# A change to a kernel

A Trainium2 kernel in Tile. Each change is traced through the code before it is run; then its result is given, and at the end why.

## The inputs

From the reference program:

~~~python
D_MODEL = 1024
BATCH = 1
SEQ = 512
DEPTH = 1
CHUNK = 64
MIX_A_WIDTH = D_MODEL // 2
MIX_B_WIDTH = D_MODEL - MIX_A_WIDTH
A_GROUPS = 8
A_GROUP_DIM = MIX_A_WIDTH // A_GROUPS
A_BLOCK = 128
B_HEADS = 8
B_HEAD_DIM = MIX_B_WIDTH // B_HEADS
B_LEFT_CHUNKS = 8
B_BAND = (B_LEFT_CHUNKS + 1) * CHUNK
REL_CLIP = 128
PEER_HEADS = 8
PEER_NKEYS = 128
PEER_EXPERTS = PEER_NKEYS * PEER_NKEYS
PEER_QDIM = 256
PEER_HALF = PEER_QDIM // 2
PEER_TOPK = 16
PEER_TOKEN_BLOCK = 128
IN_COLS = 2 * MIX_A_WIDTH + 3 * MIX_B_WIDTH
EPS = 1e-6
NEG_INF = -1e30
kernel_name = "hybrid_gmlp_chunkattn_peer_block"
_drawn_inputs = setup_inputs
def setup_inputs(seed: int = 0) -> dict:
    key = jax.random.key(seed)
    ks = jax.random.split(key, 16)
    f32 = jnp.float32
    nrm = lambda k, shape, sc: jax.random.normal(k, shape, f32) * sc
    return {
        "x": nrm(ks[0], (BATCH, SEQ, D_MODEL), 1.0),
        "ln_mix_g": 1.0 + nrm(ks[1], (DEPTH, D_MODEL), 0.02),
        "w_in": nrm(ks[2], (DEPTH, D_MODEL, IN_COLS), D_MODEL ** -0.5),
        "gmlp_norm_g": 1.0 + nrm(ks[3], (DEPTH, MIX_A_WIDTH), 0.02),
        "gmlp_w_s": nrm(ks[4], (DEPTH, A_GROUPS, A_BLOCK, A_BLOCK), A_BLOCK ** -0.5),
        "gmlp_b_s": 1.0 + nrm(ks[5], (DEPTH, A_GROUPS, A_BLOCK), 0.1),
        "q_norm_g": 1.0 + nrm(ks[6], (DEPTH, B_HEAD_DIM), 0.02),
        "k_norm_g": 1.0 + nrm(ks[7], (DEPTH, B_HEAD_DIM), 0.02),
        "rel_bias": nrm(ks[8], (DEPTH, B_HEADS, 2 * REL_CLIP + 1), 0.1),
        "w_out": nrm(ks[9], (DEPTH, D_MODEL, D_MODEL), D_MODEL ** -0.5),
        "ln_ffn_g": 1.0 + nrm(ks[10], (DEPTH, D_MODEL), 0.02),
        "peer_w_query": nrm(ks[11], (DEPTH, D_MODEL, PEER_HEADS * PEER_QDIM), D_MODEL ** -0.5),
        "peer_sub_keys": nrm(ks[12], (DEPTH, PEER_HEADS, 2, PEER_NKEYS, PEER_HALF), PEER_HALF ** -0.5),
        "peer_u": nrm(ks[13], (DEPTH, PEER_EXPERTS, D_MODEL), D_MODEL ** -0.5),
        "peer_v": nrm(ks[14], (DEPTH, PEER_EXPERTS, D_MODEL), 0.1),
    }
def setup_inputs(seed=0):
    import zlib
    import numpy as np
    out = dict(_drawn_inputs(seed))
    spreads = {}
    factors = {'ln_mix_g': 3.742,
     'gmlp_norm_g': 23.152,
     'q_norm_g': 8.0,
     'k_norm_g': 8.0,
     'rel_bias': 23.138,
     'ln_ffn_g': 64.0,
     'gmlp_b_s': 3.573}
    for name, (base, spread) in spreads.items():
        noise = np.random.default_rng([zlib.crc32(name.encode()), seed]).standard_normal(out[name].shape)
        drawn = base * np.exp(spread * noise) if base else spread * noise
        out[name] = __import__('jax').numpy.asarray(drawn.astype(out[name].dtype))
    for name, factor in factors.items():
        out[name] = (out[name] * factor).astype(out[name].dtype)
    return out
~~~

## The kernel

This version passes the check below. Parts that the changes do not touch are left out, as marked.

~~~python
import itertools
from contextlib import ExitStack
import concourse.bass as bass
import concourse.tile as tile
from concourse import mybir
from concourse.masks import make_identity
F32 = mybir.dt.float32
F32R = mybir.dt.float32r
BF16 = mybir.dt.bfloat16
I32 = mybir.dt.int32
U32 = mybir.dt.uint32
AF = mybir.ActivationFunctionType
ALU = mybir.AluOpType
AX = mybir.AxisListType
PSUM = bass.MemoryType.PSUM
DRAM = bass.MemoryType.DRAM
P = 128
D = 1024
S = 512
TT = S // P
KT = D // P
WA = 512
HB = 8
NH = 8
TOPK = 16
NK = 128
CH = 256
CW = 512
EPS = 1e-6
LOW = -3.0e38
NPAIR = [TOPK // (i + 1) for i in range(TOPK)]
NCAND = sum(NPAIR)
POFF = [sum(NPAIR[:i]) for i in range(TOPK)]
ROWS = [(i, NPAIR.index(n) + NPAIR.count(n)) for i, n in enumerate(NPAIR) if NPAIR.index(n) == i]
GT = 1
UX = 64
ND = TT - GT
T0 = GT * P
NDT = ND * P
NDU = NDT - UX
HS = NH * TOPK // 2
NB = 128
BC = 2
NCHK = NB // BC
ORDER = [*range(GT, TT), *range(GT)]
LAG = 3
RAW = 3
HI = 5
LO = 5
ROW = 4
ROWE = 4
LAGE = 2
BRIDGE = 8
LATE = 2
EARLY = 4
LEAD = 2
ON_ACT = 3
SOON = 38
PIECES = 2
AHEAD = 22
LAST = 3
SOME = 14
FILL = 1
DELAY = 6
SLACK = 4
PRIO = 400
PARTS = 4
ROUTE = 4
GB = 8
TC = 8
TG = 16
NG = NDT // TG
def bcast_rows(ap, n):
    return bass.AP(tensor=ap.tensor, offset=ap.offset, ap=[[0, P], [1, n]])
def hybrid_block(tc, x, ln1, w_in, gng, wsT, bsb, qkg, bias, w_out, ln2, wq, skT, uT, ud, vd, out):
    nc = tc.nc
    ctx = ExitStack()
    with ctx:
        const = ctx.enter_context(tc.tile_pool(name="const", bufs=1))
        wst = ctx.enter_context(tc.tile_pool(name="wst", bufs=2))
        ps_u = ctx.enter_context(tc.tile_pool(name="ps_u", bufs=2, space=PSUM))
        psa_ctx = ExitStack()
        ps_a = psa_ctx.enter_context(tc.tile_pool(name="ps_a", bufs=6, space=PSUM))
        dram = ctx.enter_context(tc.tile_pool(name="dram", bufs=1, space=DRAM))
        def pu():
            return ps_u.tile([P, 512], F32, name="pu", tag="pu")
        def pa():
            return ps_a.tile([P, 512], F32, name="pa", tag="pa")
        def big(tag, dt, bufs):
            return wst.tile([P, 1024], dt, name=tag, tag=tag, bufs=bufs)
        ident = const.tile([P, P], F32, name="ident")
        make_identity(nc, ident)
        iota_k = const.tile([P, P], F32, name="iota_k")
        nc.gpsimd.iota(iota_k, pattern=[[1, P]], base=0, channel_multiplier=0,
                       allow_small_or_imprecise_dtypes=True)
        def load_split(src, eng=nc.vector, **dims):
            raw = big("raw", F32, RAW)
            hi = big("hi", F32R, HI)
            lo = big("lo", F32R, LO)
            fold = (lambda v: v.rearrange("p (a b) -> p a b", **dims)) if dims else (lambda v: v)
            nc.sync.dma_start(fold(raw), src)
            nc.scalar.activation(hi, raw, AF.Copy)
            eng.tensor_tensor(lo, raw, hi.bitcast(F32), op=ALU.subtract)
            return fold(hi), fold(lo)
        def chunk_of(w, c, ch=CH, eng=nc.vector):
            n = 1024 // ch
            parts = [load_split(w[j * n * P:(j + 1) * n * P, c * ch:(c + 1) * ch]
                                .rearrange("(k p) n -> p k n", p=P), eng, b=ch) for j in range(KT // n)]
            def at(k, cols=slice(0, ch)):
                return tuple(v[:, k % n, cols] for v in parts[k // n])
            return at
        def mm3(ps, lh, rh, first, last):
            nc.tensor.matmul(ps, lh[0], rh[0], start=first, stop=False)
            nc.tensor.matmul(ps, lh[0], rh[1], start=False, stop=False)
            nc.tensor.matmul(ps, lh[1], rh[0], start=False, stop=last)
        def rms_scale(pool, ss, n, w):
            r = pool.tile([P, w], F32, name="rstd", tag=f"rstd{w}", bufs=2)
            nc.vector.tensor_scalar(r, ss, 1.0 / n, EPS, op0=ALU.mult, op1=ALU.add)
            nc.scalar.activation(r, r, AF.Sqrt)
            nc.vector.reciprocal(r, r)
            return r
        def norm_transposed(pool, tiles, gain, hi, lo, ts_=range(TT)):
            xs = {}
            for t in ts_:
                ss = pool.tile([P, 1], F32, name="ss", tag="ss", bufs=4)
                junk = pool.tile([P, D], BF16, name="junk", tag="junk", bufs=2)
                nc.scalar.activation(junk, tiles[t], AF.Square, accum_out=ss)
                r = rms_scale(pool, ss, D, 1)
                xt = pool.tile([P, D], F32, name="xs", tag="xs", bufs=4)
                nc.vector.scalar_tensor_tensor(xt, tiles[t], r, gain, op0=ALU.mult, op1=ALU.mult)
                xs[t] = xt
                for j in range(2):
                    ps = pa()
                    for k in range(4):
                        nc.tensor.transpose(ps[:, k * P:(k + 1) * P], xt[:, (4 * j + k) * P:(4 * j + k + 1) * P],
                                            ident)
                    to = (slice(None), slice(4 * j, 4 * j + 4), slice(t * P, (t + 1) * P))
                    pv = ps.rearrange("p (k t) -> p k t", t=P)
                    nc.scalar.copy(hi[to], pv)
                    nc.vector.tensor_tensor(lo[to], pv, hi[to].bitcast(F32), op=ALU.subtract)
            return xs
        x_r = x.rearrange("(t p) d -> t p d", p=P)
        out_r = out.rearrange("(t p) d -> t p d", p=P)
        xn_ctx = ExitStack()
        xn = xn_ctx.enter_context(tc.tile_pool(name="xn", bufs=1))
        xh = xn.tile([P, KT, S], F32R, name="xh", tag="xh", bufs=1)
        xl = xn.tile([P, KT, S], F32R, name="xl", tag="xl", bufs=1)
        xm_ctx = ExitStack()
        xm = xm_ctx.enter_context(tc.tile_pool(name="xm", bufs=1))
        mh = xm.tile([P, KT, S], F32R, name="mh")
        ml = xm.tile([P, KT, S], F32R, name="ml")
        pre_ctx = ExitStack()
        pre = pre_ctx.enter_context(tc.tile_pool(name="pre", bufs=1))
        qkT = pre.tile([P, 8, S], F32, name="qkT")
        v_sb = [pre.tile([P, WA], F32, name=f"v_sb{t}") for t in range(TT)]
        vn = [pre.tile([P, WA], F32, name=f"vn{t}") for t in range(TT)]
        ugT = pre.tile([P, 4, S], F32, name="ugT")
        def token_major(lh, ll, w, evac, by_tile=False):
            if by_tile:
                for t in by_tile:
                    ps = pu()
                    tok = slice(t * P, (t + 1) * P)
                    for k in range(KT):
                        mm3(ps, (lh[:, k, tok], ll[:, k, tok]), w(k), k == 0, k == KT - 1)
                    evac(t, ps)
# ... lines 166 to 173 left out
        with tc.tile_pool(name="prea", bufs=1) as prea:
            warm = prea.tile([P, 1], F32, name="warm")
            nc.vector.memset(warm, 1.0)
            nc.scalar.activation(warm, warm, AF.Sqrt)
            g1 = prea.tile([P, D], F32, name="g1")
            x_t = []
            for t in range(TT):
                xt = prea.tile([P, D], F32, name="x_t", tag="xq", bufs=4)
# ... lines 182 to 190 left out
            qkgt = const.tile([P, 2], F32, name="qkgt")
# ... lines 192 to 194 left out
            qk = [prea.tile([P, D], F32, name="qk", tag="xq", bufs=4) for t in range(TT)]
# ... lines 196 to 199 left out
            for t in range(TT):
                sq = prea.tile([P, D], F32, name="sq", tag="xs", bufs=4)
                nc.scalar.activation(sq, qk[t], AF.Square)
                ss = prea.tile([P, 16], F32, name="ssh", tag="ssh", bufs=2)
                nc.vector.reduce_sum(ss, sq.rearrange("p (h d) -> p h d", d=64), axis=AX.X)
                r = rms_scale(prea, ss, 64, 16)
                qn = prea.tile([P, D], F32, name="qn", tag="xs", bufs=4)
# ... lines 207 to 222 left out
        with tc.tile_pool(name="preb", bufs=1) as preb:
            wst_t = preb.tile([P, 8, P], F32, name="wst_t")
            nc.sync.dma_start(wst_t, wsT)
            nc.gpsimd.memset(wst_t[64:128, :, 0:64], 0.0)
            bst = preb.tile([P, 4, P], F32, name="bst")
            nc.sync.dma_start(bst, bsb)
            gngt = preb.tile([P, WA], F32, name="gngt")
            nc.gpsimd.dma_start(gngt, bcast_rows(gng, WA))
            def rows_of(h):
                return slice((h % 2) * 64, (h % 2) * 64 + 64)
            bts, sts, pes, pTs, pvs = [], {}, {}, {}, {}
            for h in range(HB):
                bt = preb.tile([P, S], F32, name=f"bt{h}")
# ... lines 236 to 238 left out
            def scores(t, hs):
                if hs[0] == 0:
                    sts[t] = preb.tile([P, 2, HB], F32, name="st", tag="st", bufs=2)
# ... lines 242 to 251 left out
            def weights(t, h, ps):
                st = sts[t]
                nk = (t + 1) * P
                sc = preb.tile([P, S], F32, name="sc", tag="sc", bufs=2)
                nc.vector.tensor_tensor_reduce(sc[:, :nk], ps[:, :nk], bts[h][:, S - nk:], -1.0, -LOW,
                                               op0=ALU.add, op1=ALU.min, accum_out=st[:, 0, h:h + 1])
                pe = preb.tile([P, S], F32, name="pe", tag="pe", bufs=2 * LAG + 1)
                nc.scalar.activation(pe[:, :nk], sc[:, :nk], AF.Exp, scale=-1.0, bias=st[:, 0, h:h + 1],
                                     accum_out=st[:, 1, h:h + 1])
                nc.vector.reciprocal(st[:, 1, h:h + 1], st[:, 1, h:h + 1])
                nc.vector.tensor_scalar(pe[:, :nk], pe[:, :nk], st[:, 1, h:h + 1], None, op0=ALU.mult)
                pes[t, h] = pe
            def transposed(t, h):
                pe = pes.pop((t, h))
                nk = (t + 1) * P
                pt = pu()
                for j in range(t + 1):
                    nc.tensor.transpose(pt[:, j * P:(j + 1) * P], pe[:, j * P:(j + 1) * P], ident)
                pT = preb.tile([P, S], F32, name="pT", tag="pT", bufs=3)
                nc.scalar.copy(pT[:, :nk], pt[:, :nk])
                pTs[t, h] = pT
            def values(t, hs):
                if hs[0] == 0:
                    pvs[t] = pa()
                pv = pvs[t]
                pair = slice(hs[0] // 2 * P, (hs[0] // 2 + 1) * P)
                pTh = [pTs.pop((t, h)) for h in hs]
                for j in range(t + 1):
                    for h, pT in zip(hs, pTh):
                        nc.tensor.matmul(pv[rows_of(h), pair], v_sb[j][:, h * 64:(h + 1) * 64],
                                         pT[:, j * P:(j + 1) * P], start=j == 0, stop=j == t)
            def mixed(t):
                to = (slice(None), slice(4, 8), slice(t * P, (t + 1) * P))
                pv = pvs.pop(t).rearrange("p (k t) -> p k t", t=P)
                nc.scalar.copy(mh[to], pv)
                nc.vector.tensor_tensor(ml[to], pv, mh[to].bitcast(F32), op=ALU.subtract)
            def gate_values():
                token_major(xh, xl, chunk_of(w_in, WA // CW, CW),
                            lambda t, ps: nc.vector.tensor_copy(vn[t], ps))
                for t in range(TT):
                    nc.scalar.activation(vn[t], vn[t], AF.Gelu_apprx_tanh)
                for t in range(TT):
                    ss = preb.tile([P, 1], F32, name="ss", tag="ss", bufs=4)
                    junk = preb.tile([P, WA], BF16, name="junk", tag="junk", bufs=2)
                    nc.scalar.activation(junk, vn[t], AF.Square, accum_out=ss)
                    r = rms_scale(preb, ss, WA, 1)
                    nc.vector.scalar_tensor_tensor(vn[t], vn[t], r, gngt, op0=ALU.mult, op1=ALU.mult)
            def gated():
                for c in range(2):
                    w = chunk_of(w_in, c)
                    for m in range(2):
                        ps = pa()
                        for k in range(KT):
                            mm3(ps, w(k, slice(m * P, (m + 1) * P)), (xh[:, k, :], xl[:, k, :]),
                                k == 0, k == KT - 1)
                            if k % 4 == 3:
                                if k == KT - 1:
                                    nc.vector.tensor_copy(ugT[:, 2 * c + m, :], ps)
                                yield
            def spatial():
                for t in range(TT):
                    ps = pa()
                    for g in range(8):
                        nc.tensor.matmul(ps[(g % 2) * 64:(g % 2) * 64 + 64, (g // 2) * P:(g // 2 + 1) * P],
                                         vn[t][:, g * 64:(g + 1) * 64], wst_t[:, g, :], start=True, stop=True)
                    nc.vector.tensor_tensor(vn[t].rearrange("p (g i) -> p g i", i=P),
                                            ps.rearrange("p (g i) -> p g i", i=P), bst, op=ALU.add)
                    yield
            def gated_values():
                nc.scalar.activation(ugT, ugT, AF.Gelu_apprx_tanh)
                for t in range(TT):
                    tok = slice(t * P, (t + 1) * P)
                    a = vn[t].rearrange("p (g i) -> p g i", i=P)
                    nc.vector.tensor_tensor(a, a, ugT[:, :, tok], op=ALU.mult)
                    nc.scalar.activation(mh[:, 0:4, tok], a, AF.Copy)
                    nc.vector.tensor_tensor(ml[:, 0:4, tok], a, mh[:, 0:4, tok].bitcast(F32), op=ALU.subtract)
# ... lines 328 to 349 left out
        xbp = ctx.enter_context(tc.tile_pool(name="xbp", bufs=1, side="right"))
        xch = xbp.tile([P, KT, NDU], F32R, name="xch")
        xcl = xbp.tile([P, KT, NDU], F32R, name="xcl")
        xbh = xn.tile([P, KT, S], F32R, name="xbh", tag="xh", bufs=1)
        xbl = xn.tile([P, KT, S], F32R, name="xbl", tag="xl", bufs=1)
        x2d = dram.tile([TT, P, D], F32, name="x2d")
        xbd = dram.tile([2, P, D], F32, name="xbd")
        with tc.tile_pool(name="prec", bufs=1) as preb:
            g2row = preb.tile([P, D], F32, name="g2row")
            nc.gpsimd.dma_start(g2row, bcast_rows(ln2, D))
            x2 = []
            for t in range(TT):
                xt = preb.tile([P, D], F32, name="x2", tag="x2", bufs=TT)
                nc.sync.dma_start(xt, x_r[t])
                x2.append(xt)
            def residual(c):
                cs = slice(c * CW, (c + 1) * CW)
                return lambda t, ps: nc.vector.tensor_tensor(x2[t][:, cs], x2[t][:, cs], ps, op=ALU.add)
# ... lines 368 to 377 left out
        ps_x = ctx.enter_context(tc.tile_pool(name="ps_x", bufs=1, space=PSUM))
        ps_a = ctx.enter_context(tc.tile_pool(name="ps_b", bufs=4, space=PSUM))
        def px():
            return ps_x.tile([P, D], F32, name="px", tag="px")
        rt = ctx.enter_context(tc.tile_pool(name="rt", bufs=1, side="right"))
        eidx = rt.tile([P, TT, NH * TOPK], F32, name="eidx")
        gate = rt.tile([P, TT, NH * TOPK], F32, name="gate")
        eint = rt.tile([P, NH * TOPK], I32, name="eint")
        hw = rt.tile([P, NH * TOPK], F32, name="hw")
        actp = ctx.enter_context(tc.tile_pool(name="actp", bufs=1, side="right"))
        acts = {}
        gat_ctx = ExitStack()
        gat = gat_ctx.enter_context(tc.tile_pool(name="gat", bufs=1, side="right"))
        xbu = px()
        row = gat.tile([P, D], F32, name="rowe", tag="rowe", bufs=ROWE)
# ... lines 393 to 396 left out
        eu = gat.tile([P, HS], F32, name="eu")
        eui = gat.tile([P, HS], I32, name="eui")
        du = gat.tile([P, HS], F32, name="du")
        dots = gat.tile([P, NH // 2, 2, TOPK], F32, name="dots")
        early, issued = [], []
        def gather_early(n):
            rows = []
            for j in early[:n]:
                row = gat.tile([P, D], F32, name="rowe", tag="rowe", bufs=ROWE)
                nc.gpsimd.indirect_dma_start(out=row, out_offset=None, in_=ud,
                                             in_offset=bass.IndirectOffsetOnAxis(ap=eui[:, j:j + 1], axis=0))
                rows.append((j, row))
            del early[:n]
            issued.append(rows)
        def dots_early(lag):
            while len(issued) > lag:
                for j, row in issued.pop(0):
                    nc.vector.scalar_tensor_tensor(row, row, 1.0, xbu, op0=ALU.mult, op1=ALU.mult,
                                                   accum_out=du[:, j:j + 1])
        def indices_early(h):
            js = slice(h // 2 * TOPK, (h // 2 + 1) * TOPK)
            nc.gpsimd.dma_start(eu[0:P - UX, js], eidx[P - UX:P, TT - 1, (h + 1) * TOPK:(h + 2) * TOPK])
            nc.scalar.copy(eu[P - UX:P, js], eidx[P - UX:P, TT - 1, h * TOPK:(h + 1) * TOPK])
        def ready_early(h):
            js = slice(h // 2 * TOPK, (h // 2 + 1) * TOPK)
            nc.scalar.copy(eui[:, js], eu[:, js])
            early.extend(range(js.start, js.stop))
        def weights_early(part):
            own = slice(P - UX, P)
            d = du.rearrange("p (a k) -> p a k", k=TOPK)
            if part == 0:
                nc.vector.tensor_copy(dots[own, :, 0, :], d[own])
                nc.gpsimd.dma_start(dots[own, :, 1, :], d[0:P - UX])
            else:
                nc.scalar.activation(dots[own], dots[own], AF.Gelu_apprx_tanh)
                nc.vector.tensor_tensor(gate[own, TT - 1, :], gate[own, TT - 1, :],
                                        dots[own].rearrange("p a b k -> p (a b k)"), op=ALU.mult)
        ready, begun, more = [], [], []
        def split_tile(i, eng):
            c, b = divmod(i, BC)
            if b == 0:
                slot = c % (AHEAD + 1)
                acts[c] = (actp if slot < SOME else more[0]).tile([P, BC, NDU], F32, name="act", tag=f"act{slot}")
            ready.append((c, b, load_split(uT[i], eng, b=P)))
        def multiply_tile(whole=False):
            c, b, (hi, lo) = ready.pop(0)
            ps = pu()
            for k in range(KT):
                x2 = (xbh[:, k, T0:T0 + NDU], xbl[:, k, T0:T0 + NDU]) if whole else (xch[:, k, :], xcl[:, k, :])
                mm3(ps[:, :NDU], (hi[:, k, :], lo[:, k, :]), x2, k == 0, k == KT - 1)
            begun.append((c, b, ps))
        def activate_tile():
            c, b, ps = begun.pop(0)
            nc.scalar.activation(acts[c][:, b, :], ps[:, :NDU], AF.Gelu_apprx_tanh)
        def first_products(i, n, eng=nc.vector, whole=False):
            for j in range(i, i + n):
                split_tile(j, eng)
                multiply_tile(whole)
                activate_tile()
                yield
        bits = rt.tile([P, 6], U32, name="bits")
        for i in range(6):
            nc.vector.memset(bits[:, i:i + 1], 1 << i)
        routing = ExitStack()
        rq = routing.enter_context(tc.tile_pool(name="rq", bufs=1))
        sd = dram.tile([NH, P, LATE, 2 * NK], F32, name="sd")
        def top16(val, pos, src, scratch):
            nc.vector.max(val[:, 0:8], src)
            nc.vector.max_index(pos[:, 0:8], val[:, 0:8], src)
            nc.vector.match_replace(scratch, val[:, 0:8], src, LOW)
            nc.vector.max(val[:, 8:16], scratch)
            nc.vector.max_index(pos[:, 8:16], val[:, 8:16], scratch)
        def keys(pool, n):
            return (pool.tile([P, 2, n, 2, TOPK], F32, name="top", tag="top", bufs=2),
                    pool.tile([P, n, 2, TOPK], U32, name="pos", tag="pos", bufs=2))
        def best_keys(pool, top, pos, u, p2, src):
            rep = pool.tile([P, NK], F32, name="rep", tag="rep", bufs=2)
            top16(top[:, 0, u, p2, :], pos[:, u, p2, :], src, rep)
        def pairs(pool, top, pos, n):
            nc.scalar.activation(top[:, 1, :, 0, :], pos[:, :, 0, :], AF.Copy, scale=float(NK))
            nc.scalar.copy(top[:, 1, :, 1, :], pos[:, :, 1, :])
            cand = pool.tile([P, 2, n, NCAND], F32, name="cand", tag="cand", bufs=2)
            a = top.rearrange("p a t q r -> p (a t) q r")
            c = cand.rearrange("p a t n -> p (a t) n")
            for i, j in ROWS:
                m, w = j - i, NPAIR[i]
                full = [P, 2 * n, m, w]
                nc.vector.tensor_tensor(c[:, :, POFF[i]:POFF[i] + m * w].rearrange("p c (m n) -> p c m n", n=w),
                                        a[:, :, 1, None, 0:w].to_broadcast(full),
                                        a[:, :, 0, i:j, None].to_broadcast(full), op=ALU.add)
            return cand
        def choose(pool, cand, n, best, to, mask, tree):
            nc.gpsimd.tensor_copy(tree, cand[:, 1, :, None, 0:32].to_broadcast([P, n, TOPK, 32]))
            bpos = pool.tile([P, n, TOPK], U32, name="bpos", tag="bpos", bufs=2)
            for t in range(n):
                rep = pool.tile([P, NCAND], F32, name="rep2", tag="rep2", bufs=2)
                top16(best(t), bpos[:, t, :], cand[:, 0, t, :], rep)
                yield
            nc.vector.tensor_tensor(mask.rearrange("p (l n) -> p l n", l=6),
                                    bpos.rearrange("p t k -> p (t k)")[:, None, :]
                                    .to_broadcast([P, 6, n * TOPK]),
                                    bits[:, :, None].to_broadcast([P, 6, n * TOPK]), op=ALU.bitwise_and)
            mask = mask.rearrange("p (l t k) -> p l t k", t=n, k=TOPK)
            for i in reversed(range(6)):
                if i == 5:
                    m = NCAND - 32
                    other = cand[:, 1, :, None, 32:NCAND].to_broadcast([P, n, TOPK, m])
                else:
                    m = 1 << i
                    other = tree[:, :, :, m:2 * m]
                nc.vector.copy_predicated(tree[:, :, :, 0:m],
                                          mask[:, i, :, :, None].to_broadcast([P, n, TOPK, m]), other)
                if i % 2 == 1:
                    yield
            nc.vector.tensor_copy(to, tree[:, :, :, 0])
            yield
        def softmax(pool, best, n):
            full = [P, n, TOPK]
            ex = pool.tile(full, F32, name="ex")
            nc.vector.tensor_tensor(ex, best, best[:, :, 0:1].to_broadcast(full), op=ALU.subtract)
            nc.scalar.activation(ex, ex, AF.Exp)
            zs = pool.tile([P, n], F32, name="zs")
            nc.vector.reduce_sum(zs, ex, axis=AX.X)
            nc.vector.reciprocal(zs, zs)
            nc.vector.tensor_tensor(best, ex, zs[:, :, None].to_broadcast(full), op=ALU.mult)
        NOW = TT - LATE
        def candidates(h, top, pos):
            w = chunk_of(wq, h, eng=nc.gpsimd)
            skt = rq.tile([P, 2, NK], F32, name="skt", tag="skt", bufs=2)
            nc.sync.dma_start(skt, skT[:, 2 * h:2 * h + 2, :])
            qts = []
            for p2 in range(2):
                ps = pa()
                for k in range(KT):
                    mm3(ps, w(k, slice(p2 * P, (p2 + 1) * P)), (xbh[:, k, :], xbl[:, k, :]),
                        k == 0, k == KT - 1)
                qt = rq.tile([P, S], F32, name="qt", tag="qt", bufs=2)
                nc.scalar.copy(qt, ps)
                qts.append(qt)
            fill = first_products((len(acts)) * BC, FILL * BC, nc.gpsimd, True)
            next(fill, None)
            dots_early(1)
            gather_early(EARLY)
            late = rq.tile([P, LATE, 2, NK], F32, name="late", tag="late", bufs=2)
            for p2 in range(2):
                sp = pa()
                for t in range(TT):
                    nc.tensor.matmul(sp[:, t * P:(t + 1) * P], qts[p2][:, t * P:(t + 1) * P],
                                     skt[:, p2, :], start=True, stop=True)
                sv = sp.rearrange("p (t n) -> p t n", n=NK)
                sc = rq.tile([P, NOW, NK], F32, name="scr", tag="scr", bufs=2)
                nc.scalar.copy(sc, sv[:, LATE:, :])
                nc.scalar.copy(late[:, :, p2, :], sv[:, 0:LATE, :])
                for t in range(NOW):
                    best_keys(rq, top, pos, h % 2 * NOW + t, p2, sc[:, t, :])
            nc.scalar.dma_start(sd[h], late.rearrange("p t a n -> p t (a n)"))
            for _ in fill:
                pass
        def heads_of(x, t, h, n):
            return x[:, t, h * TOPK:(h + n) * TOPK].rearrange("p (h k) -> p h k", k=TOPK)
        def choose_now(h, cand):
            n = 2 * NOW
            mask = pa()[:, 0:6 * n * TOPK].bitcast(U32)
            tree = rq.tile([P, n, TOPK, 32], F32, name="tree", tag="tree", bufs=1)
            js = slice(h * TOPK, (h + 2) * TOPK)
            for _ in choose(rq, cand, n, lambda u: heads_of(gate, LATE + u % NOW, h, 2)[:, u // NOW, :],
                            eidx[:, LATE:, js].rearrange("p t (h k) -> p h t k", k=TOPK), mask, tree):
                pass
        def route_late(pool, t, b, tree_of, sums=True):
            n = NH // PARTS
            sc = pool.tile([P, n, 2, NK], F32, name="scl", tag="scl", bufs=1)
            nc.sync.dma_start(sc.rearrange("p h a n -> p h (a n)"),
                              sd[b * n:(b + 1) * n, :, t, :].rearrange("h p a -> p h a"))
            top, pos = keys(pool, n)
            for h in range(n):
                for p2 in range(2):
                    best_keys(pool, top, pos, h, p2, sc[:, h, p2, :])
                    yield
            cand = pairs(pool, top, pos, n)
            yield
            mask = pool.tile([P, 6 * n * TOPK], U32, name="mask", tag="mask", bufs=1)
            best = heads_of(gate, t, b * n, n)
            yield from choose(pool, cand, n, lambda u: best[:, u, :], heads_of(eidx, t, b * n, n), mask,
                              tree_of().rearrange("p (h k m) -> p h k m", h=n, k=TOPK))
            if sums:
                softmax(pool, best, n)
        for _ in first_products(0, BC, nc.vector, True):
            pass
        cands, top, pos = None, None, None
        for h in range(NH + 1):
            if h > 2 and h % 2 == 1:
                ready_early(h - 3)
            dots_early(1)
            gather_early(EARLY)
            if h % 2 == 0 and h > 0:
                cands = pairs(rq, top, pos, 2 * NOW)
            if h < NH:
                if h % 2 == 0:
                    top, pos = keys(rq, 2 * NOW)
                candidates(h, top, pos)
            else:
                for _ in first_products(len(acts) * BC, BRIDGE, nc.gpsimd, True):
                    pass
            if h % 2 == 0 and h > 0:
                choose_now(h - 2, cands)
                indices_early(h - 2)
            if h == 4:
                nc.gpsimd.tensor_copy(xch, xbh[:, :, T0:T0 + NDU])
                nc.gpsimd.tensor_copy(xcl, xbl[:, :, T0:T0 + NDU])
        softmax(rq, gate[:, LATE:, :].rearrange("p t (h k) -> p (t h) k", k=TOPK), NOW * NH)
        ready_early(NH - 2)
        routing.close()
        xn_ctx.close()
        gd = dram.tile([NB // GB, P, NG, GB * TG], F32, name="gd")
        more.append(ctx.enter_context(tc.tile_pool(name="more", bufs=1)))
        gp_ctx = ExitStack()
        gp = gp_ctx.enter_context(tc.tile_pool(name="gp", bufs=1))
        def indices_of(t):
            ei = gp.tile([P, NH * TOPK], I32, name="ei", tag="ei", bufs=1)
            ii = gp.tile([P, 2, NH * TOPK], I32, name="ii", tag="ii", bufs=1)
            ff = gp.tile([P, 2, NH * TOPK], F32, name="ff", tag="ff", bufs=2)
            nc.scalar.copy(ei, eidx[:, t, :])
            nc.vector.tensor_scalar(ii[:, 0, :], ei, 7, None, op0=ALU.logical_shift_right)
            nc.vector.tensor_scalar(ii[:, 1, :], ei, NK - 1, None, op0=ALU.bitwise_and)
            nc.scalar.copy(ff, ii)
            return ff
        def gates_of(t, ff):
            ps = pa()
            nc.tensor.transpose(ps[:, 0:P], ff[:, 0, :], ident)
            nc.tensor.transpose(ps[:, P:2 * P], ff[:, 1, :], ident)
            nc.tensor.transpose(ps[:, 2 * P:3 * P], gate[:, t, :], ident)
            it = ps[:, 0:2 * P].rearrange("p (a t) -> p a t", a=2)
            gt = gp.tile([P, P], F32, name="gt", tag="gt", bufs=2)
            nc.scalar.copy(gt, ps[:, 2 * P:3 * P])
            ni = gp.tile([P, P], F32, name="ni", tag="ni", bufs=2)
            nc.scalar.activation(ni, ps[:, 0:P], AF.Copy, scale=-1.0)
            return it, ni, gt
        def second_one_hot(g, c):
            it, ni, gt = g
            ts_ = slice(c * TC, (c + 1) * TC)
            full = [P, TC, P]
            bm = gp.tile([P, TC, P], F32, name="bm", tag="bm", bufs=LEAD + 1)
            nc.vector.tensor_tensor(bm, iota_k[:, None, :].to_broadcast(full),
                                    it[:, 1, ts_, None].to_broadcast(full), op=ALU.is_equal)
            nc.gpsimd.tensor_tensor(bm, bm, gt[:, ts_, None].to_broadcast(full), op=ALU.mult)
            return bm
        def first_one_hot(g, c, on_act):
            it, ni, gt = g
            ts_ = slice(c * TC, (c + 1) * TC)
            full = [P, TC, P]
            am = gp.tile([P, TC, P], F32, name="am", tag="am", bufs=LEAD + 1)
            if on_act:
                for i in range(TC):
                    nc.scalar.activation(am[:, i, :], iota_k, AF.Abs, bias=ni[:, c * TC + i:c * TC + i + 1])
                nc.scalar.activation(am, am, AF.Relu, scale=-1.0, bias=1.0)
            else:
                nc.vector.tensor_tensor(am, iota_k[:, None, :].to_broadcast(full),
                                        it[:, 0, ts_, None].to_broadcast(full), op=ALU.is_equal)
            return am
        def products(am, bm, c, st):
            for q in range(TC // 4):
                ps = pa()
                for i in range(4):
                    nc.tensor.matmul(ps[:, i * P:(i + 1) * P], am[:, 4 * q + i, :], bm[:, 4 * q + i, :],
                                     start=True, stop=True)
                t0 = (c * TC + 4 * q) % TG
                nc.scalar.copy(st[:, :, t0:t0 + 4], ps.rearrange("p (t b) -> p b t", b=NB))
        def store(at, st):
            n = ((at[0] - GT) * P + at[1] * TC) // TG
            nc.scalar.dma_start(gd[:, :, n, :].rearrange("q p f -> p q f"),
                                st.rearrange("p (q b) t -> p q (b t)", b=GB))
        order = [(t, c) for t, cs in ((TT - 2, range(P // TC)), (TT - 1, range((P - UX) // TC)),
                                      (GT, range(P // TC)), (TT - 1, range((P - UX) // TC, P // TC))) for c in cs]
        steps = len(order)
        late = [i for i, at in enumerate(order) if at[0] == GT][0]
        own = steps - UX // TC
        bms, ams, gs, ff = {}, {}, {}, {}
        i0 = len(acts) * BC
        split = i0
        def split_next(eng=nc.gpsimd):
            nonlocal split
            if split < AHEAD * BC:
                split_tile(split, eng)
                split += 1
        def route_rest():
            for b in range(PARTS):
                yield from route_late(gp, GT, b, lambda: gat.tile([P, D], F32, name="tree", tag="rowe", bufs=ROWE),
                                      False)
            softmax(gp, heads_of(gate, GT, 0, NH), NH)
        engines = {getattr(mybir.EngineType, e) for e in ("PE", "DVE", "Activation", "Pool")}
        rest = route_rest()
        with tc.manual_schedule(engines=engines):
            ff[TT - 2] = indices_of(TT - 2)
            split_next()
            gs[TT - 2] = gates_of(TT - 2, ff.pop(TT - 2))
            split_next()
            for n in range(steps + LEAD):
                if n < steps:
                    t, c = order[n]
                    bms[n] = second_one_hot(gs[t], c)
                if n >= LEAD:
                    m = n - LEAD
                    c = order[m][1]
                    if c * TC % TG == 0:
                        st, at = gp.tile([P, NB, TG], F32, name="gst", tag="gst", bufs=2), order[m]
                    products(ams.pop(m), bms.pop(m), c, st)
                    if (c + 1) * TC % TG == 0:
                        store(at, st)
                while begun:
                    activate_tile()
                if n < steps:
                    t, c = order[n]
                    ams[n] = first_one_hot(gs[t], c, n % ON_ACT == 1 and n < steps - 4)
                dots_early(LAGE)
                for _ in range(PIECES):
                    next(rest, None)
                if n < steps:
                    gather_early((len(early) + max(0, SOON - n) - 1) // max(1, SOON - n))
                if n == P // TC - 4:
                    ff[TT - 1] = indices_of(TT - 1)
                if n == P // TC - 2:
                    gs[TT - 1] = gates_of(TT - 1, ff[TT - 1])
                if n == late - 4:
                    for _ in rest:
                        pass
                    ff[GT] = indices_of(GT)
                if n == late - 2:
                    gs[GT] = gates_of(GT, ff.pop(GT))
                if n == own - 7:
                    dots_early(0)
                    weights_early(0)
                if n == own - 4:
                    weights_early(1)
                if n == own - 2:
                    gs[TT - 1] = gates_of(TT - 1, ff.pop(TT - 1))
                here = (AHEAD * BC - i0 - LAST * BC) * (n + 1) // steps
                while split - len(ready) - i0 < min(here, AHEAD * BC - i0 - LAST * BC):
                    multiply_tile()
                    split_next()
            while ready:
                multiply_tile()
                split_next(nc.vector)
                if len(begun) > 1:
                    activate_tile()
            while begun:
                activate_tile()
        gp_ctx.close()
        gat_ctx.close()
        ep = ctx.enter_context(tc.tile_pool(name="ep", bufs=1))
        xb0 = ep.tile([P, D], F32, name="xb0")
        nc.sync.dma_start(xb0, xbd[0])
        acc0 = ep.tile([P, D], F32, name="acc0")
        nc.sync.dma_start(acc0, x2d[0])
        def route_gathered(b):
            for _ in route_late(ep, 0, b, lambda: ep.tile([P, D], F32, name="tree", tag="row", bufs=ROW)):
                pass
            hs = slice(b * NH // PARTS * TOPK, (b + 1) * NH // PARTS * TOPK)
            nc.scalar.copy(eint[:, hs], eidx[:, 0, hs])
        def gather_u(j):
            row = ep.tile([P, D], F32, name="row", tag="row", bufs=ROW)
            nc.gpsimd.indirect_dma_start(out=row, out_offset=None, in_=ud,
                                         in_offset=bass.IndirectOffsetOnAxis(ap=eint[:, j:j + 1], axis=0))
            nc.vector.scalar_tensor_tensor(row, row, 1.0, xb0, op0=ALU.mult, op1=ALU.mult,
                                           accum_out=hw[:, j:j + 1])
            if j % TOPK == TOPK - 1:
                hs = slice(j + 1 - TOPK, j + 1)
                nc.scalar.activation(hw[:, hs], hw[:, hs], AF.Gelu_apprx_tanh)
                nc.vector.tensor_tensor(hw[:, hs], hw[:, hs], gate[:, 0, hs], op=ALU.mult)
        def gather_v(j):
            row = ep.tile([P, D], F32, name="row", tag="row", bufs=ROW)
            nc.gpsimd.indirect_dma_start(out=row, out_offset=None, in_=vd,
                                         in_offset=bass.IndirectOffsetOnAxis(ap=eint[:, j:j + 1], axis=0))
            nc.vector.scalar_tensor_tensor(acc0, row, hw[:, j:j + 1], acc0, op0=ALU.mult, op1=ALU.add)
        gathers = []
        for h in range(NH + 1):
            for j in range(TOPK):
                if h < NH:
                    gathers.append((gather_u, h * TOPK + j))
                if h > 0:
                    gathers.append((gather_v, (h - 1) * TOPK + j))
        def gather_some(n):
            for _ in range(min(n, len(gathers))):
                f, j = gathers.pop(0)
                f(j)
        acx = px()
        accs = [[acx[:, 0:512], acx[:, 512:]]] + [[pa() for _ in range(2)] for _ in range(ND - 1)]
        gcs = {}
        def second_product(c):
            if (c * BC) % GB == 0:
                gc = ep.tile([P, NG, GB, TG], F32, name="gc", tag="gc", bufs=2)
# ... lines 787 to 792 left out
            wh = ep.tile([P, BC, NDT], F32R, name="wh", tag="wh", bufs=2)
            wl = ep.tile([P, BC, NDT], F32R, name="wl", tag="wl", bufs=2)
# ... lines 795 to 822 left out
        with tc.manual_schedule(engines={mybir.EngineType.PE}):
# ... lines 824 to 837 left out
        for t in range(ND):
            res = ep.tile([P, D], F32, name="res", tag="row", bufs=ROW)
# ... lines 840 to 844 left out
def layouts(inputs):
# ... lines 846 to 849 left out
    a = {
# ... lines 851 to 857 left out
        "qkg": np.stack([np.tile(f["q_norm_g"][0], 2), np.tile(f["k_norm_g"][0], 2)], axis=1),
# ... lines 859 to 868 left out
def kernel(**inputs):
# ... lines 870 to 873 left out
    for name, a in layouts(inputs).items():
        arrays[f"in_{name}"] = a
        args.append(nc.dram_tensor(f"in_{name}", a.shape, mybir.dt.from_np(a.dtype), kind="ExternalInput").ap())
    args.append(nc.dram_tensor("out_0", (S, D), F32, kind="ExternalOutput").ap())
# ... lines 878 to 882 left out
~~~

## The check

Each version is built for the chip and then run in the instruction-level simulator with its race detector on. The run must end, and the outputs must be finite and agree with the reference within bounds. A version can fail by a data race, a semaphore race, a deadlock, NaN or inf, wrong values, a read of memory that it has not written, or a refusal by the build. The simulator fills memory that was never written with NaN and refuses most reads of bytes that still belong to an earlier tile. Tile gives a tile its slot at its first write; tiles of one tag take their slots in the order in which the code first writes them, while other ready work may be reordered; a deadlock over slots is found when the kernel is built. The race detector takes semaphore waits and drains, with what follows from them, as order. Queue order serves between TensorE's matmuls and transposes, except in the row-tile case below; on another engine it does not order a compute instruction's write after an earlier compute instruction's read, whatever the distance. It also counts as data races, when nothing orders them, two engines on one PSUM bank and 32-partition quadrant, reads included; two matmuls from different row tiles of one tiling mode into one bank and quadrant; and two Pool instructions in which different Q7 cores both read or both write the same 16 partitions, the cores being counted from each operand's start partition. A wait on an engine's compute instruction covers its earlier compute instructions. Most reads of SBUF or PSUM bytes last written under another tensor's name are refused, padding included.

## Change 1, to the kernel above

~~~diff
--- before.py
+++ after.py
@@ -49,18 +49,18 @@
 LO = 5
 ROW = 4
 ROWE = 4
-LAGE = 2
-BRIDGE = 8
+LAGE = 1
+BRIDGE = 9
 LATE = 2
-EARLY = 4
+EARLY = 2
+HALF = 3
 LEAD = 2
 ON_ACT = 3
 SOON = 38
 PIECES = 2
-AHEAD = 22
+AHEAD = 21
 LAST = 3
 SOME = 14
-FILL = 1
 DELAY = 6
 SLACK = 4
 PRIO = 400
@@ -520,48 +520,48 @@
             nc.vector.reciprocal(zs, zs)
             nc.vector.tensor_tensor(best, ex, zs[:, :, None].to_broadcast(full), op=ALU.mult)
         NOW = TT - LATE
-        def candidates(h, top, pos):
-            w = chunk_of(wq, h, eng=nc.gpsimd)
-            skt = rq.tile([P, 2, NK], F32, name="skt", tag="skt", bufs=2)
-            nc.sync.dma_start(skt, skT[:, 2 * h:2 * h + 2, :])
-            qts = []
-            for p2 in range(2):
-                ps = pa()
-                for k in range(KT):
-                    mm3(ps, w(k, slice(p2 * P, (p2 + 1) * P)), (xbh[:, k, :], xbl[:, k, :]),
-                        k == 0, k == KT - 1)
-                qt = rq.tile([P, S], F32, name="qt", tag="qt", bufs=2)
-                nc.scalar.copy(qt, ps)
-                qts.append(qt)
-            fill = first_products((len(acts)) * BC, FILL * BC, nc.gpsimd, True)
-            next(fill, None)
-            dots_early(1)
-            gather_early(EARLY)
-            late = rq.tile([P, LATE, 2, NK], F32, name="late", tag="late", bufs=2)
-            for p2 in range(2):
-                sp = pa()
-                for t in range(TT):
-                    nc.tensor.matmul(sp[:, t * P:(t + 1) * P], qts[p2][:, t * P:(t + 1) * P],
-                                     skt[:, p2, :], start=True, stop=True)
-                sv = sp.rearrange("p (t n) -> p t n", n=NK)
-                sc = rq.tile([P, NOW, NK], F32, name="scr", tag="scr", bufs=2)
-                nc.scalar.copy(sc, sv[:, LATE:, :])
-                nc.scalar.copy(late[:, :, p2, :], sv[:, 0:LATE, :])
-                for t in range(NOW):
-                    best_keys(rq, top, pos, h % 2 * NOW + t, p2, sc[:, t, :])
-            nc.scalar.dma_start(sd[h], late.rearrange("p t a n -> p t (a n)"))
-            for _ in fill:
-                pass
+        def queries(j):
+            h, p2 = divmod(j, 2)
+            w = ws.pop(j)
+            ps = pa()
+            for k in range(KT):
+                mm3(ps, w(k), (xbh[:, k, :], xbl[:, k, :]), k == 0, k == KT - 1)
+            qt = rq.tile([P, S], F32, name="qt", tag="qt", bufs=2)
+            nc.scalar.copy(qt, ps)
+            return qt
+        def key_scores(j, qt):
+            h, p2 = divmod(j, 2)
+            if p2 == 0:
+                skts[h] = rq.tile([P, 2, NK], F32, name="skt", tag="skt", bufs=2)
+                nc.sync.dma_start(skts[h], skT[:, 2 * h:2 * h + 2, :])
+                kept[h] = rq.tile([P, LATE, 2, NK], F32, name="late", tag="late", bufs=2)
+            sp = pa()
+            for t in range(TT):
+                nc.tensor.matmul(sp[:, t * P:(t + 1) * P], qt[:, t * P:(t + 1) * P],
+                                 skts[h][:, p2, :], start=True, stop=True)
+            sv = sp.rearrange("p (t n) -> p t n", n=NK)
+            sc = rq.tile([P, NOW, NK], F32, name="scr", tag="scr", bufs=2)
+            nc.scalar.copy(sc, sv[:, LATE:, :])
+            nc.scalar.copy(kept[h][:, :, p2, :], sv[:, 0:LATE, :])
+            if p2 == 1:
+                nc.scalar.dma_start(sd[h], kept[h].rearrange("p t a n -> p t (a n)"))
+            return sc
         def heads_of(x, t, h, n):
             return x[:, t, h * TOPK:(h + n) * TOPK].rearrange("p (h k) -> p h k", k=TOPK)
-        def choose_now(h, cand):
+        def choose_now(h, top, pos):
             n = 2 * NOW
-            mask = pa()[:, 0:6 * n * TOPK].bitcast(U32)
+            cand = pairs(rq, top, pos, n)
+            yield
+            mask = rq.tile([P, 6 * n * TOPK], U32, name="mask", tag="mask", bufs=1)
             tree = rq.tile([P, n, TOPK, 32], F32, name="tree", tag="tree", bufs=1)
             js = slice(h * TOPK, (h + 2) * TOPK)
-            for _ in choose(rq, cand, n, lambda u: heads_of(gate, LATE + u % NOW, h, 2)[:, u // NOW, :],
-                            eidx[:, LATE:, js].rearrange("p t (h k) -> p h t k", k=TOPK), mask, tree):
-                pass
+            yield from choose(rq, cand, n, lambda u: heads_of(gate, LATE + u % NOW, h, 2)[:, u // NOW, :],
+                              eidx[:, LATE:, js].rearrange("p t (h k) -> p h t k", k=TOPK), mask, tree)
+            indices_early(h)
+            yield
+            yield
+            yield
+            ready_early(h)
         def route_late(pool, t, b, tree_of, sums=True):
             n = NH // PARTS
             sc = pool.tile([P, n, 2, NK], F32, name="scl", tag="scl", bufs=1)
@@ -582,29 +582,59 @@
                 softmax(pool, best, n)
         for _ in first_products(0, BC, nc.vector, True):
             pass
-        cands, top, pos = None, None, None
-        for h in range(NH + 1):
-            if h > 2 and h % 2 == 1:
-                ready_early(h - 3)
-            dots_early(1)
-            gather_early(EARLY)
-            if h % 2 == 0 and h > 0:
-                cands = pairs(rq, top, pos, 2 * NOW)
-            if h < NH:
-                if h % 2 == 0:
+        engines = {getattr(mybir.EngineType, e) for e in ("PE", "DVE", "Activation", "Pool")}
+        def route_rest():
+            for b in range(PARTS):
+                yield from route_late(gat, GT, b, lambda: gat.tile([P, D], F32, name="tree"),
+                                      False)
+            softmax(gat, heads_of(gate, GT, 0, NH), NH)
+        rest = route_rest()
+        ws, skts, kept = {}, {}, {}
+        ws[0] = chunk_of(wq, 0, P)
+        pieces = iter(())
+        i = BC
+        with tc.manual_schedule(engines=engines):
+            split_tile(i, nc.gpsimd)
+            for j in range(2 * NH):
+                h, p2 = divmod(j, 2)
+                if j + 1 < 2 * NH:
+                    ws[j + 1] = chunk_of(wq, j + 1, P)
+                qt = queries(j)
+                i += 1
+                split_tile(i, nc.gpsimd)
+                multiply_tile(True)
+                activate_tile()
+                sc = key_scores(j, qt)
+                if j % 4 == 0:
                     top, pos = keys(rq, 2 * NOW)
-                candidates(h, top, pos)
-            else:
-                for _ in first_products(len(acts) * BC, BRIDGE, nc.gpsimd, True):
-                    pass
-            if h % 2 == 0 and h > 0:
-                choose_now(h - 2, cands)
-                indices_early(h - 2)
-            if h == 4:
-                nc.gpsimd.tensor_copy(xch, xbh[:, :, T0:T0 + NDU])
-                nc.gpsimd.tensor_copy(xcl, xbl[:, :, T0:T0 + NDU])
-        softmax(rq, gate[:, LATE:, :].rearrange("p t (h k) -> p (t h) k", k=TOPK), NOW * NH)
-        ready_early(NH - 2)
+                for _ in range(HALF):
+                    next(pieces, None)
+                dots_early(LAGE)
+                gather_early(EARLY)
+                for t in range(NOW):
+                    best_keys(rq, top, pos, h % 2 * NOW + t, p2, sc[:, t, :])
+                dots_early(LAGE)
+                gather_early(EARLY)
+                if j >= NH:
+                    next(rest, None)
+                if j % 4 == 3:
+                    pieces = itertools.chain(pieces, choose_now(h - 1, top, pos))
+            for b in range(BRIDGE):
+                i += 1
+                split_tile(i, nc.gpsimd)
+                multiply_tile(True)
+                activate_tile()
+                if b == 0:
+                    for _ in pieces:
+                        pass
+                elif b < 4:
+                    dots_early(LAGE)
+                    gather_early(EARLY)
+            multiply_tile(True)
+            activate_tile()
+            nc.gpsimd.tensor_copy(xch, xbh[:, :, T0:T0 + NDU])
+            nc.gpsimd.tensor_copy(xcl, xbl[:, :, T0:T0 + NDU])
+            softmax(rq, gate[:, LATE:, :].rearrange("p t (h k) -> p (t h) k", k=TOPK), NOW * NH)
         routing.close()
         xn_ctx.close()
         gd = dram.tile([NB // GB, P, NG, GB * TG], F32, name="gd")
@@ -678,13 +708,6 @@
             if split < AHEAD * BC:
                 split_tile(split, eng)
                 split += 1
-        def route_rest():
-            for b in range(PARTS):
-                yield from route_late(gp, GT, b, lambda: gat.tile([P, D], F32, name="tree", tag="rowe", bufs=ROWE),
-                                      False)
-            softmax(gp, heads_of(gate, GT, 0, NH), NH)
-        engines = {getattr(mybir.EngineType, e) for e in ("PE", "DVE", "Activation", "Pool")}
-        rest = route_rest()
         with tc.manual_schedule(engines=engines):
             ff[TT - 2] = indices_of(TT - 2)
             split_next()
~~~

### Trace

1. Hunks in order.
 - Constants: `LAGE` 2→1, `BRIDGE` 8→9, `EARLY` 4→2, `HALF = 3` added, `AHEAD` 22→21, `FILL` removed.
 - `candidates` becomes `queries` and `key_scores` (tags `pa`, `qt`, `skt`, `late`, `scr`; DRAM `sd`).
 - `choose_now` becomes a generator. Its `mask` moves from PSUM to `rq`, and it calls `indices_early` and `ready_early`.
 - The routing loop becomes 16 half-head steps under `manual_schedule`, with `wq` in 128-column chunks. `xch`/`xcl` are copied at its end.
 - `route_rest` starts earlier and uses pool `gat`, with its own `tree` instead of a `rowe` slot. The later definition is removed.

2. Weight indexing. `ws[j + 1] = chunk_of(wq, j + 1, P)` gives n = 1024//128 = 8, so there is one part of shape [P, 8, 128] and `at(k)` takes its default 128 columns. Chunk j covers columns 128j to 128j+127. The old slice for h, p2 began at 256h + 128·p2 = 128j, the same place. The last trip, j = 15, pops `ws[15]`, made at j = 14. Nothing is missing.

3. Can `hi`/`lo` (5 slots) or `raw` (3) deadlock in code order? Before the loop `ws[0]` and tile 2 are live. At j = 0, `ws[1]` is added, `queries(0)` finishes with `ws[0]`, tile 3 is added, and `multiply_tile` finishes with tile 2. At j = 7, `ws[7]`, tile 9, `ws[8]` and tile 10 are involved, so at most four are live even if `ws[7]` is counted late. Each raw is consumed by the copy and the subtract written right after its load. Code order on the four engines is therefore a sequence in which every needed release comes earlier.

4. Expert tiles. `first_products(0, BC, ...)` does 0 and 1, and `split_tile(2)` follows. The 16 trips split 3..18 and multiply 2..17. Nine bridge trips split 19..27 and multiply 18..26. The closing `multiply_tile(True)` takes 27, so `ready` and `begun` end empty. Does `more[0]` get touched while empty? The highest c is 27//2 = 13, slot 13 < `SOME` = 14, so no. Then `i0` = 28 and `split` continues at 28. c = 14 goes to `more`, which was appended after the routing closed.

5. The generator. Per `choose_now`: one yield after `pairs`, four in the top-16 loop, three at i = 5, 3, 1, one at the end of `choose`, then three after `indices_early`: 12 yields. Appended at j = 3, it gets 3 nexts at each of j = 4..7, exactly 12. At j = 8 the first next runs `ready_early(0)`, then starts the generator for h = 2. Its `top, pos` were bound as arguments at j = 7, so the rebinding by `keys` at j = 8 does not reach it. At j = 8 the third `top` takes the slot of the first, last used by `pairs` at j = 4. `tree` and `mask` (1 slot each) are used by one generator at a time, because `chain` is sequential. At b == 0 the `for _ in pieces` loop ends h = 4 and runs h = 6 wholly, so `eidx`, `gate` and `eui` are complete before `softmax`.

6. Half-written keys? At j = 0..3, `h % 2 * NOW + t` with both p2 fills units 0..3, both halves. `pairs` first runs at j = 4. All of `top` and `pos` is written.

7. Row slots. `dots_early(1)` leaves at most one batch of 2, and `gather_early(2)` makes 4 rows = `ROWE`. Columns 0..15 become ready at j = 8 and go out four per trip through j = 11; 16..31 go in j = 12..15. After b = 0, 32 remain, and b = 1..3 take 6, leaving 26. In the main loop (26 + 38 − 1)//38 = 1, and one a step lasts through n = 25. Steps are 16+8+16+8 = 48, `own` = 40, and `dots_early(0)` runs at n = 33, so every column of `du` is written before `weights_early(0)`.

8. Early `route_rest`. `if j >= NH: next(rest, None)` gives eight steps at j = 8..15. One part has 4 + 1 + 2 + 3 + 1 = 11 yields, so only b = 0 is reached. It reads `sd[0:2]` at token tile 1, stored at j = 1 and j = 3. Could a later `sd[h]` store meet that read? Heads differ, and Tile tracks the DRAM tile; even a whole-tile order would only make a store wait on a load whose own inputs are older, so no cycle. Parts 1..3 need 33 further yields and the remainder of part 0. At n = `late` − 4 = 20, `for _ in rest` drains whatever is left before `indices_of(GT)`. The separate `tree` no longer competes with gathered rows.

9. Operands. The `mask` in SBUF is written and read by VectorE from partition 0, like its partners, so no quadrant mismatch. The Pool copies to `xch`/`xcl` are SBUF to SBUF over 128 partitions from partition 0, columns 128..447 of 512. They are written before the first non-whole `multiply_tile`. No Pool operand touches PSUM, and starts match across cores. Both accesses to `sp` are ScalarE copies after the matmuls; PSUM stays at 2 + 2 + 4 banks.

10. Space while routing, bytes per partition: const 1056, wst 13·4096 = 53248, xn 32768. `rq`: 2048+4096+4096+2048+2048+1024+1024+3200+512+448+8192+1536+1024+64 = 31360. Right side: xbp 20480, rt 5152, actp 35840, gat 17664 plus the moved 12320 = 29984, together 91456. Total 209888 against about 208 KiB.

11. Space in the gate phase. `gp` without routing: 512+1024+2048+1024+1024+12288+12288+16384 = 46592. `more` holds slots 14..21: 8·2560 = 20480. The total is 1056+53248+20480+46592+91456 = 212832, right at about 208 KiB. With the old `AHEAD`, another 2560 would not fit, so 21 resolves this count. The Trainium skill's SBUF page gives about 208 KiB usable. Some tile lines are left out, so this fit is the narrowest point, but the printed sum fits.

12. Later work. `here` becomes 8·(n+1)//48, at most one product a step, activated at the next step; `pu` has 2 slots. The closing loop splits through tile 41. The parts of `second_product` that use the buffers are left out and not guessed at; slots stay `AHEAD` + 1 = 22. `FILL` has no remaining printed use, and the second manual block uses `engines` and `rest` defined earlier.

13. Forecast: no fault follows from the printed lines. The riskiest new access is the early load of `sd[0:2]`, closed by the stores at j = 1 and j = 3 ahead of j = 8. The remaining doubt is the narrow fit and the unseen lines. The version should pass.

Verdict before the run: it passes the check (chance of passing: 80 in 100).

### Result

The version passed the check.

## Why change 1 passed

A near version deadlocked:

~~~text
DeadlockException: Deadlock detected!
Tile scl_4310 (needed by I-4311, InstDMACopy from kernel.py::568) is waiting for a slot of tag 'scl' (without tag= or offset=, a tile's tag is its name) of pool 'gat' (bufs=1); all of that tag's slots are held by scl_2980.
Tile rowe_3095 (needed by I-3098, InstDMACopy from kernel.py::406) is waiting for a slot of tag 'rowe' (without tag= or offset=, a tile's tag is its name) of pool 'gat' (bufs=4); all of that tag's slots are held by rowe_2968, rowe_2972, rowe_2976, rowe_3091.
[cut]
~~~

From that version to this one:

~~~diff
--- before.py
+++ after.py
@@ -50,8 +50,8 @@
 ROW = 4
 ROWE = 4
-LAGE = 2
+LAGE = 1
 BRIDGE = 9
 LATE = 2
-EARLY = 3
+EARLY = 2
 HALF = 3
 LEAD = 2
@@ -59,5 +59,5 @@
 SOON = 38
 PIECES = 2
-AHEAD = 22
+AHEAD = 21
 LAST = 3
 SOME = 14
@@ -586,5 +586,5 @@
         def route_rest():
             for b in range(PARTS):
-                yield from route_late(gat, GT, b, lambda: gat.tile([P, D], F32, name="tree", tag="rowe", bufs=ROWE),
+                yield from route_late(gat, GT, b, lambda: gat.tile([P, D], F32, name="tree"),
                                       False)
             softmax(gat, heads_of(gate, GT, 0, NH), NH)
@@ -611,6 +611,8 @@
                     next(pieces, None)
                 dots_early(LAGE)
+                gather_early(EARLY)
                 for t in range(NOW):
                     best_keys(rq, top, pos, h % 2 * NOW + t, p2, sc[:, t, :])
+                dots_early(LAGE)
                 gather_early(EARLY)
                 if j >= NH:
~~~

The riskiest place is the `rowe` ring, `ROWE` = 4 slots, inside a block that fixes the Pool and DVE orders. The message says Tile gave `rowe_3095` no slot while 2968, 2972, 2976 and 3091 held all four.

From the code, the near version gathered three rows once a trip and left two batches pending. Empty batches count in `issued` too. The batch of j = 8 would be reduced only at j = 11, after nine rows were gathered. The fifth row, at j = 9, needs a slot that only a DVE reduction written later frees. In DVE order that reduction stands behind the `ws[12]` subtract of j = 11. Tiles of one tag are first written in code order, so that subtract's `lo` must follow the `lo` of expert tile 13, which is a Pool subtract of j = 10 queued behind the blocked gather. The `scl_4310` wait is likely a consequence, since `scl_2980` is read by DVE work after that point.

The passing version calls `dots_early(LAGE)` before every `gather_early(EARLY)`, with `LAGE` = 1 and `EARLY` = 2. One pending batch plus the new one is 2 + 2 = 4 rows, so each release is written before the gather that needs it. Calling the pair twice a trip allows four gathers a trip, where the near version had three.

The separate `tree` also matters: in `rowe` it would be a fifth tenant beside four rows. At j = 9 part 0 had not reached `choose`, so the message does not show that risk; that combination is not run.

On a chip. No chip run of this version is shown, and a pass in the simulator leaves that open.

The trace in hindsight. The forecast was right. Step 7 decided it: one batch of 2 left by `dots_early(1)` plus 2 new rows equals `ROWE`. Step 8 adds that `tree` no longer takes one of those slots. The counts of 12 yields, 26 remaining rows, 44 − 8 = 36 remaining route yields, and 212832 bytes recompute. Step 7 counted slots without following the Pool and DVE orders that make an excess fatal. The result settles for the check the narrow fit of step 11 and the left-out `second_product` lines that step 12 did not guess at.

To carry over. When gathers move into a manually scheduled block, multiply batch size by batches pending at each gather, the new one included, add any other tile of that tag, and compare with the slots. Check that each releasing reduction is written before the gather that needs its slot.
